# A change to a kernel

A Trainium2 kernel in raw Bass. Each change is traced through the code before it is run; then its result is given, and at the end why.

## The inputs

From the reference program:

~~~python
D_MODEL = 1024
BATCH = 1
SEQ = 512
DEPTH = 4
N_MIXERS = 3
EXPAND = 2
D_INNER = EXPAND * D_MODEL
CONF_KERNEL = 31
SHORT_KERNEL = 3
FOX_HEADS = 16
FOX_HEAD_DIM = D_INNER // FOX_HEADS
Q_BLOCK = 128
NORM_EPS = 1e-6
N_A = (DEPTH + 2) // 3
N_B = (DEPTH + 1) // 3
N_C = DEPTH // 3
DEPTH_2 = 1
HEAD_DIM = 64
N_HEADS_A = 8
N_IDX_HEADS = 8
IDX_DIM = 32
TOPK_TOKENS = 256
N_HEADS_B = 8
N_KV_GROUPS_B = 2
HEADS_PER_GROUP = N_HEADS_B // N_KV_GROUPS_B
CMP_BLOCK = 32
CMP_STRIDE = 16
CMP_HIDDEN = 128
SLC_BLOCK = 64
N_SLC_BLOCKS = 16
WINDOW = 512
FORCED_SCORE = 1.0e4
N_BUCKETS = 32
MAX_DISTANCE = 128
D_FF = 4 * D_MODEL
Q_BLOCK_A = 128
Q_BLOCK_B = 64
EPS = 1e-6
W_QA = N_HEADS_A * HEAD_DIM
W_KA = HEAD_DIM
W_VA = HEAD_DIM
W_QI = N_IDX_HEADS * IDX_DIM
W_KI = IDX_DIM
W_WI = N_IDX_HEADS
W_QB = N_HEADS_B * HEAD_DIM
W_KVB = 6 * N_KV_GROUPS_B * HEAD_DIM
W_GB = 3 * N_HEADS_B
W_GATE = 2 * D_MODEL
_drawn_inputs = setup_inputs
def setup_inputs(seed=0):
    out = dict(first_inputs(seed))
    for name, value in second_inputs(seed + 1).items():
        if name != "x":
            out[name + "_2"] = value
    return out
def setup_inputs(seed=0):
    import zlib
    import numpy as np
    out = dict(_drawn_inputs(seed))
    spreads = {}
    factors = {'a_conv_b': 3.935,
     'a_ln_b': 7.112,
     'b_q_norm': 3.692,
     'b_k_norm': 4.119,
     'norm_mix_2': 5.909,
     'cmp_pe_k_2': 8.0,
     'cmp_pe_v_2': 4.081,
     'norm_mlp_2': 3.504,
     'norm_final_2': 2.719}
    for name, (base, spread) in spreads.items():
        noise = np.random.default_rng([zlib.crc32(name.encode()), seed]).standard_normal(out[name].shape)
        drawn = base * np.exp(spread * noise) if base else spread * noise
        out[name] = __import__('jax').numpy.asarray(drawn.astype(out[name].dtype))
    for name, factor in factors.items():
        out[name] = (out[name] * factor).astype(out[name].dtype)
    return out
~~~

## The kernel

This version passes the check below. Parts that the changes do not touch are left out, as marked.

~~~python
from contextlib import ExitStack
import numpy as np
import concourse.bass as bass
from concourse import mybir
ALU = mybir.AluOpType
ACT = mybir.ActivationFunctionType
F32 = mybir.dt.float32
F32R = mybir.dt.float32r
P = 128
T = 512
NB = T // P
D = 1024
KD = D // P
E = 2048
# ... lines 15 to 18 left out
PAD = TAPS - 1
# ... lines 20 to 22 left out
NDIST = T + P
# ... lines 24 to 31 left out
class Queue:
    def __init__(self, sem):
        self.sem, self.n, self.ops, self.seen = sem, 0, [], {}
    def wait(self, *waits):
        for sem, value in flat(waits):
            if self.seen.get(sem, 0) < value:
                self.seen[sem] = value
                self.ops.append((None, sem, value))
    def do(self, fn, *waits):
        self.wait(*waits)
        self.n += 1
        self.ops.append((fn, self.sem, 1))
        return (self.sem, self.n)
# ... lines 45 to 47 left out
    def dma(self, out, in_, line, *waits):
        self.wait(*waits)
        line.n += 16
        self.ops.append((lambda e: e.dma_start(out, in_), line.sem, 16))
        return (line.sem, line.n)
# ... lines 53 to 65 left out
        self.t, self.free = t, []
# ... lines 67 to 70 left out
def build_program(nc, x, a_norm, a_w_in, a_conv_w, a_conv_b, a_ln_g, a_ln_b, a_w_out, b_norm,
# ... lines 72 to 75 left out
    with ctx:
        def sb(name, cols, dt=F32):
# ... lines 78 to 80 left out
        def line(name):
            return Line(sem(name))
        X = sb("X", KD * T)
        WR = sb("WR", 2 * 2048)
        HH = sb("HH", 8 * T, F32R)
        HL = sb("HL", 8 * T, F32R)
        WH = sb("WH", 2 * 2048, F32R)
        WL = sb("WL", 2 * 2048, F32R)
# ... lines 89 to 91 left out
        ident = sb("ident", P)
# ... lines 93 to 97 left out
        CW = sb("CW", 2 * 496)
        SM = sb("SM", 512)
        HT = sb("HT", 2 * T)
        SQ = sb("SQ", 2 * T)
        DG = sb("DG", 2 * T)
        AR = sb("AR", 21500)
        banks = [Bank(ctx.enter_context(nc.psum_tensor(f"ps{i}", [P, T], F32))) for i in range(8)]
        pe, dve, act, pool, sp = (Queue(sem(f"s_{n}")) for n in ("pe", "dve", "act", "pool", "sp"))
        l_ld = line("l_ld")
# ... lines 107 to 112 stand in the diff
            return ap.rearrange("p (a b) -> p a b", a=a)
        def xs(k):
            return X[:, k * T:(k + 1) * T]
        def ar(o, n=T):
            return AR[:, o:o + n]
        small_at = [0]
        def small(n):
            if small_at[0] + n > 512:
                small_at[0] = 0
            o = small_at[0]
            small_at[0] += n
            return SM[:, o:o + n]
        def mms(group, *waits):
            pe.wait(*waits)
            for n, (o, l, r, st, sp_) in enumerate(group):
                fn = lambda e, o=o, l=l, r=r, st=st, sp_=sp_: e.matmul(
                    o, l, r, start=st, stop=sp_, skip_group_check=True)
                if n == len(group) - 1:
                    return pe.do(fn)
                pe.quiet(fn)
        def transposes(group, *waits):
            pe.wait(*waits)
            for n, (o, i, idn) in enumerate(group):
                fn = lambda e, o=o, i=i, idn=idn: e.transpose(o, i, idn)
                if n == len(group) - 1:
                    return pe.do(fn)
                pe.quiet(fn)
        def activ(o, i, f, *waits, **kw):
            return act.do(lambda e: e.activation(o, i, f, **kw), *waits)
        def copy_a(o, i, *waits, **kw):
            return activ(o, i, ACT.Copy, *waits, **kw)
        def tt(q, o, a, b, op, *waits):
            return q.do(lambda e: e.tensor_tensor(o, a, b, op), *waits)
        def ts(q, o, a, s1, s2, op0, op1, *waits):
            if op1 is None:
                return q.do(lambda e: e.tensor_scalar(o, a, s1, None, op0), *waits)
            return q.do(lambda e: e.tensor_scalar(o, a, s1, s2, op0, op1), *waits)
        def stt(o, a, s, b, op0, op1, *waits):
            return dve.do(lambda e: e.scalar_tensor_tensor(o, a, s, b, op0, op1), *waits)
        def copy_v(o, i, *waits):
            return dve.do(lambda e: e.tensor_copy(o, i), *waits)
        def copy_p(o, i, *waits):
            return pool.do(lambda e: e.tensor_copy(o, i), *waits)
        specs = []
        def cols(w, *runs):
            specs.append(("in", w, runs))
# ... lines 159 to 164 left out
        def layer_a_chunks(j):
            for i in range(KE):
                cols(a_w_in[j], (i * P, P), (E + i * P, P))
            for i in range(KE // 2):
                cols(a_w_in[j], (2 * E + 256 * i, 256))
# ... lines 170 to 172 left out
        cols(b_w_in[0], (4 * E, 16))
        for i in range(KE // 2):
            cols(b_w_in[0], (3 * E + 256 * i, 256))
        for h in range(16):
            if h % 4 == 0:
                deep(b_w_in[0], 2 * E + h * P, 0)
                deep(b_w_in[0], 2 * E + h * P, 4)
            cols(b_w_in[0], (h * P, P), (E + h * P, P))
        for k in range(0, KE, 2):
            rows(b_w_out[0], k)
        for i in range(KE):
            cols(c_w_in[0], (2 * E + i * P, P), (i * P, P))
            cols(c_w_in[0], (E + i * P, P), (3 * E + i * P, P))
        for k in range(0, KE, 2):
            rows(c_w_out[0], k)
# ... lines 188 to 200 stand in the diff
        for i in range(8):
            cols(w2in, (2240 + 256 * i, 256))
        for quad in range(2):
            wide(w_branch_a[0], 512 * quad)
            wide(w_branch_b[0], 512 * quad)
        for k in range(0, KD, 2):
            rows(w_out[0], k)
        for i in range(16):
            cols(w_mlp_in[0], (256 * i, 256))
# ... lines 210 to 212 left out
        at = [0]
        def halves(kind, tile, i, width):
            t = tile[:, (i % 2) * 2048:(i % 2 + 1) * 2048]
            if kind == "in":
                t = t.rearrange("p (k c) -> p k c", k=8)
                if width <= 128:
                    return [t[:, :, 0:width]]
                return [t[:, :, 0:128], t[:, :, 128:width]]
            t = t.rearrange("p (k c) -> p k c", k=2 if kind == "out" else 4)
            if kind == "out":
# ... lines 223 to 226 left out
        def load(i):
            if i >= len(specs):
                return
            kind, w, what = specs[i]
# ... lines 231 to 233 left out
            c.width = 256
            if kind == "in":
                dst = slot.rearrange("p (k c) -> p k c", k=8)
                src = w.rearrange("(k p) n -> p k n", p=P)
                o = 0
                for c0, n in what:
                    c.landed = sp.dma(dst[:, :, o:o + n], src[:, :, c0:c0 + n], l_w[i % 2], before)
                    o += n
                c.width = o
            elif kind == "out":
                src = w.rearrange("(k p) n -> p k n", p=P)[:, what:what + 2, :]
                c.landed = sp.dma(slot.rearrange("p (k c) -> p k c", k=2), src, l_w[i % 2], before)
            else:
                c0, k0 = what if kind == "deep" else (what, 0)
                src = w.rearrange("(k p) n -> p k n", p=P)[:, k0:k0 + 4, c0:c0 + 512]
                c.landed = sp.dma(slot.rearrange("p (k c) -> p k c", k=4), src, l_w[i % 2], before)
        def split(i):
            if i >= len(specs):
                return
            c, kind = chunks[i], specs[i][0]
# ... lines 254 to 259 stand in the diff
                b = tt(pool, l, r, h, ALU.subtract, a, last)
                c.ready.append([a, b])
            c.taken = [a, b]
            load(i + 2)
        def next_chunk():
            i = at[0]
            at[0] += 1
            if i == 0:
                split(0)
            split(i + 1)
            return chunks[i]
        ready_h = [None] * 8
        def hs(tile, k, sl=slice(0, T)):
            return tile[:, k * T + sl.start:k * T + sl.stop]
        def gemm(c, half, o, *waits):
            group = []
            for k in range(8):
                for n, (w, h) in enumerate(((c.hi, HH), (c.hi, HL), (c.lo, HH))):
                    group.append((o, w[half][:, k, :], hs(h, k), k == 0 and n == 0, k == 7 and n == 2))
            pe.wait(c.ready[half], *waits)
# ... lines 280 to 292 stand in the diff
            if use_ln:
                t1 = activ(s, v, ACT.Ln, t0)
                t2 = activ(y, s, ACT.Exp, t1, scale=-0.5)
            else:
                t1 = activ(s, v, ACT.Sqrt, t0)
                t2 = dve.do(lambda e: e.reciprocal(y, s), t1)
            t3_ = tt(dve, a, y, v, ALU.mult, t2)
            t4 = tt(dve, b, a, y, ALU.mult, t3_)
            t5 = ts(dve, c, b, -0.5, 1.5, ALU.mult, ALU.add, t4)
            return r, tt(dve, r, y, c, ALU.mult, t5), t0
# ... lines 303 to 310 left out
        def column_sums(o, tile, first, last, *waits):
            return mms([(o[:, tb:tb + 1], tile[:, tb * P:(tb + 1) * P], ones[:, 0:1], first and tb == 0, last)
                        for tb in range(NB)], *waits)
        def diagonal(col, ready):
# ... lines 315 to 320 left out
        def spread(diag, o, *waits):
            i, dg, made = diag
            dg_free[i] = mms([(o, ones[:, :], dg, True, True)], made, *waits)
# ... lines 324 to 332 left out
        def normalise(g):
            st, bc = banks[6], banks[7]
            r, t, read = mean_square(st)
# ... lines 336 to 347 left out
        def project(nk, tile):
            slot_free = [h_free[0]] * 8
            c = None
            for k in range(nk):
                src, made = tile(k)
# ... lines 353 to 357 left out
                for n in range(8):
                    sl = slice(n * P, (n + 1) * P)
# ... lines 360 to 375 left out
        g1 = pool.do(lambda e: e.affine_select(out=ident[:, :], in_=ident[:, :], compare_op=ALU.not_equal, fill=1.0,
                                               base=0, pattern=[[-1, P]], channel_multiplier=1), g0)
        g2 = pool.do(lambda e: e.affine_select(out=SM0, in_=SM0, compare_op=ALU.is_ge, fill=NEG,
                                               base=0, pattern=[[-1, P]], channel_multiplier=1), g0)
# ... lines 380 to 414 left out
        table = ar(5400, 16)
# ... lines 416 to 430 left out
        b.free = [v2]
# ... lines 432 to 438 left out
        b1, b2 = banks[4], banks[6]
# ... lines 440 to 442 left out
        t1 = copy_v(gd[0:16, 0:T], b1[0:16, :], t)
        t2 = copy_v(gd[0:16, T:NDIST], b2[0:16, 0:P], t)
        b1.free, b2.free = [t1], [t2]
        scratch = nc.dram_tensor("bias_by_distance", (16, NDIST), F32).ap()
        bias_out = pool.dma(scratch, gd[0:16, :], l_b, t2)
        pool.wait(bias_out)
        VQ = sb("VQ", 1)
        bq_t = ts(dve, VQ[:, :], va["q_norm"], P ** -0.5, None, ALU.mult, None, v1)
        def layer_a(j):
# ... lines 452 to 531 left out
            def pump(n):
                while n > 0 and work:
                    try:
                        next(work[0])
                        n -= 1
                    except StopIteration:
                        work.pop(0)
            def statistics(behind):
                while stats["n"] < KE - behind and conv_done[min(stats["n"] + behind, KE - 1)] is not None:
# ... lines 541 to 543 left out
                    first = sums.free if i == 0 else None
# ... lines 545 to 561 left out
            for i in range(KE):
                c = next_chunk()
                bv, bg = banks[2 * (i % 2)], banks[2 * (i % 2) + 1]
# ... lines 565 to 604 left out
            r, t, read = rsqrt_small(var, NB, 1.0 / E, False, q)
            b0, b1 = banks[0], banks[1]
            q = tt(dve, mr, mu, r, ALU.mult, t, qm)
            t0 = spread(diagonal(r, t), b0[:, :], b0.free)
            t1 = spread(diagonal(mr, q), b1[:, :], b1.free)
# ... lines 610 to 621 left out
        LP = {}
        lp_free = {}
        def softmax_rows(key, logits, bias, n, at_, made, bank):
            p = LP["tiles"][at_][:, 0:n]
# ... lines 626 to 631 left out
        def layer_b():
            normalise(va["b_norm"])
            o = 0
            def take(n):
                nonlocal o
                o += n
                return ar(o - n, n)
            Z = [take(T) for _ in range(KE)]
            V = [take(NB * T) for _ in range(2)]
            PT = [take(1280) for _ in range(2)]
            LP["tiles"] = [take((i + 1) * P) for i in range(NB)]
            lp_free.clear()
            RAW = [take(T) for _ in range(2)]
            QN = [take(T) for _ in range(2)]
            KN = [take(T) for _ in range(2)]
            CB = [take(T) for _ in range(2)]
            NEGC = take(T)
            SELH = take(2 * P)
            LF = take(64)
            FB = take(16)
            tri = RAW[0]
            fb = pool.dma(FB, bass.AP(b_f_bias.tensor, 0, [[0, P], [1, 16]]), l_b2, h_free[0])
            g = pool.do(lambda e: e.memset(tri, 1.0), h_free[0])
            tri_ready = pool.do(lambda e: e.affine_select(out=tri[:, 0:P], in_=tri[:, 0:P], compare_op=ALU.is_ge,
                                                          fill=0.0, base=0, pattern=[[1, P]],
                                                          channel_multiplier=-1), g)
# ... lines 658 to 664 stand in the diff
                t1 = tt(dve, f[:, tb * 16:(tb + 1) * 16], b[:, tb * 16:(tb + 1) * 16], FB, ALU.add, t, fb)
            b.free = [t1]
            t2 = activ(ab, f, ACT.Abs, t1)
            t2 = activ(ex, ab, ACT.Exp, t2, scale=-1.0)
            t2 = activ(ab, ex, ACT.Ln, t2, bias=1.0)
            t3_ = ts(dve, mn, f, 0.0, None, ALU.min, None, t1)
            t4 = tt(dve, LF, mn, ab, ALU.subtract, t2, t3_)
            raw_free = [None, None]
            z_ready = [None] * KE
            for i in range(KE // 2):
                c = next_chunk()
                for half in range(2):
                    n = 2 * i + half
                    b = banks[n % 4]
                    t = gemm(c, half, b[:, :], b.free)
                    z_ready[n] = activ(Z[n], b[:, :], ACT.Silu, t)
                    b.free = [z_ready[n]]
                c.used = t
                if i == 1:
                    b = banks[6]
                    t = mms([(b[0:16, tb * P:T], LF[:, tb * 16:(tb + 1) * 16], tri[:, 0:T - tb * P],
                              tb == 0, tb == NB - 1) for tb in range(NB)], t4, tri_ready, b.free)
                    negc = copy_a(NEGC[0:16, :], b[0:16, :], t, scale=-1.0)
# ... lines 688 to 694 left out
            def values(h):
                s = (h // 4) % 2
                for part_ in range(2):
                    c = next_chunk()
                    for tb in range(NB):
                        b = banks[tb]
                        sl = slice(tb * P, (tb + 1) * P)
                        group = []
                        for kk in range(4):
                            k = 4 * part_ + kk
                            wh, wl = c.hi[kk // 2][:, kk % 2, :], c.lo[kk // 2][:, kk % 2, :]
# ... lines 706 to 728 left out
            def statistics(h):
# ... lines 730 to 735 left out
                rs, t, read = rsqrt_small(b[:, 0:8], 8, 1.0 / P, True, t)
# ... lines 737 to 778 left out
            def turn(h, i):
# ... lines 780 to 786 left out
                dst = PT[s][:, off[i]:off[i] + n]
# ... lines 788 to 834 left out
        def layer_c():
# ... lines 836 to 838 left out
            cs = [ar(o + i * T) for i in range(2)]
# ... lines 840 to 844 left out
            for i in range(KE):
# ... lines 846 to 848 left out
                b0, b1, b2, b3 = banks[4 * s:4 * s + 4]
                t0 = gemm(c, 0, b0[:, :], b0.free)
# ... lines 851 to 868 left out
        def second():
            normalise(va["norm_mix"])
            o = 0
            def take(n):
                nonlocal o
                o += n
                return ar(o - n, n)
            B = take(8 * T)
            QA = [take(T) for _ in range(4)]
            QB = [take(T) for _ in range(4)]
            KA = take(T)
            KS = [take(T) for _ in range(2)]
            KW = [take(T) for _ in range(2)]
            VAA = take(NB * 64)
            VS = take(NB * P)
            VW = take(NB * P)
            S = take(1280)
            PC = take(NB * 256)
            PCT = take(2 * T)
            CK = take(64)
            CV = take(P)
# ... lines 890 to 981 stand in the diff
            b = banks[2]
            t = gemm(c, 0, b[:, :], b.free)
            ka = copy_a(KA, b[:, :], t, done1)
# ... lines 985 to 1010 stand in the diff
                for h in range(8):
                    b = banks[4 + h % 4]
# ... lines 1013 to 1032 stand in the diff
                for rnd in range(16):
                    mt = {}
                    for i in (1, 2, 3):
                        n = (i + 1) * P
                        acc = S[:, off[i]:off[i] + n]
                        m = m8[i][rnd % 2]
                        mt[i] = dve.do(lambda e, m=m, acc=acc: e.max(m, acc), tok[i])
                        yield
                    for i in (1, 2, 3):
                        n = (i + 1) * P
                        acc = S[:, off[i]:off[i] + n]
                        m = m8[i][rnd % 2]
                        tok[i] = dve.do(lambda e, m=m, acc=acc: e.match_replace(acc, m, acc, -3.4e38), mt[i])
                        yield
                for i in (1, 2, 3):
                    n = (i + 1) * P
                    mr = MR[:, off[i]:off[i] + n]
                    mr_ready[i] = ts(dve, mr, S[:, off[i]:off[i] + n], -3.3e38, NEG, ALU.is_gt, ALU.mult, tok[i])
                    yield
            mr_ready = [None] * NB
            work = [best()]
            def pump(n):
                while n > 0 and work:
                    try:
                        next(work[0])
# ... lines 1058 to 1063 stand in the diff
                for half in range(2):
                    b = banks[half]
# ... lines 1066 to 1116 stand in the diff
                last = c0 - 16 * (ncmp - 1)
                bias = B3[:, :, last:c0 + 1:16][:, :, ::-1]
# ... lines 1119 to 1125 stand in the diff
                q = ts(dve, mx, mx, -1e29, None, ALU.max, None, q)
                q = tt(dve, pc, pc, mx.unsqueeze(2).broadcast_to([P, 8, ncmp]), ALU.subtract, q)
                q = activ(pc, pc, ACT.Exp, q)
                q = dve.do(lambda e, sm=sm, pc=pc: e.tensor_reduce(sm, pc, mybir.AxisListType.X, ALU.add), q)
# ... lines 1130 to 1144 stand in the diff
                u.p = []
                for i in range(NB):
                    n = (i + 1) * P
                    b = banks[4 + i % 2]
                    masked = u.masked and i > 0
                    group = [(b[:, 0:n], u.q[:, i * P:(i + 1) * P], u.k[:, 0:n], True, not masked)]
                    if masked:
                        group.append((b[:, 0:n], identr[:, :], MR[:, off[i]:off[i] + n], False, True))
                    t = mms(group, u.ready, mr_ready[i] if masked else None, idx_done, b.free)
                    bias = u.bias[:, 0:n][:, ::-1]
                    u.p.append(softmax_rows(i, b[:, 0:n], bias, n, u.at + i, [t, u.table], b))
                    u.read = b.free
                    pump(3)
                rinv = small(4)
                r = dve.do(lambda e: e.reciprocal(rinv, u.sums), [x[1] for x in u.p])
                if u.gate is not None:
                    r = tt(dve, rinv, rinv, u.gate, ALU.mult, r, g_ready)
                u.pn = [ts(pool, p, p, rinv[:, i:i + 1], None, ALU.mult, None, r) for i, (p, _) in enumerate(u.p)]
            pt_free = [None]
            def unit_weigh(u):
                ev = []
                def turn(i):
                    n = (i + 1) * P
                    b = banks[6 + i % 2]
                    t = transposes([(b[:, k * P:(k + 1) * P], u.p[i][0][:, k * P:(k + 1) * P], ident[:, :])
                                    for k in range(i + 1)], u.pn[i], b.free)
                    lp_free[u.at + i] = t
                    e = copy_a(PT[:, off[i]:off[i] + n], b[:, 0:n], t, pt_free[0])
                    b.free = [e]
                    ev.append(e)
                def pv(i):
                    ot = u.o[u.row:u.row + 64, i * P:(i + 1) * P]
                    group = []
                    if u.compressed:
                        r = 32 * (u.h % 4)
                        g = u.h // 4
                        group.append((ot, CV[r:r + 32, g * 64:(g + 1) * 64],
                                      PCT[r:r + 32, g * T + i * P:g * T + (i + 1) * P], i == 0, False))
                    for k in range(i + 1):
                        group.append((ot, u.v(k), PT[:, off[i] + k * P:off[i] + (k + 1) * P],
                                      u.first and i == 0 and k == 0 and not u.compressed, k == i))
                    return mms(group, ev[i], u.v_ready, cv, pct_ready, u.o.free if u.first else None)
                turn(0)
                turn(1)
                pv(0)
                turn(2)
                pv(1)
                turn(3)
                pv(2)
                t = pv(3)
                pt_free[0] = t
                if u.last:
                    u.out_ready = copy_v(u.dst, u.o[u.row:u.row + 64, :], t)
                    u.o.free = [u.out_ready]
            G3 = G.rearrange("p (b k) -> p k b", b=NB)
            units = []
            for h in range(8):
                for br in range(2):
                    u = Chunk()
                    u.h, u.row, g = h, 64 * (h % 2), h // 4
                    u.q = QB[h // 2][u.row:u.row + 64, :]
                    u.k = (KS, KW)[br][g][u.row:u.row + 64, :]
                    u.bias, u.table, u.masked = B[:, h * T:(h + 1) * T], b_ready, False
                    u.ready = [qb_ready, kk]
                    u.gate = G3[:, 8 * (br + 1) + h, :]
                    u.compressed, u.first, u.last = br == 0, br == 0, br == 1
                    u.v = lambda k, br=br, g=g: (VS, VW)[br][:, k * P + g * 64:k * P + (g + 1) * 64]
                    u.v_ready = [vs_ready, vw_ready]
                    u.o = banks[h % 2]
                    u.dst = QB[h // 2][u.row:u.row + 64, :]
                    units.append(u)
            for h in range(8):
                u = Chunk()
                u.h, u.row = h, 64 * (h % 2)
                u.q = QA[h // 2][u.row:u.row + 64, :]
                u.k = KA[u.row:u.row + 64, :]
                u.bias, u.masked = B[:, h * T:(h + 1) * T], True
                u.ready, u.gate = [qa_ready, ka], None
                u.compressed, u.first, u.last = False, True, True
                u.v = lambda k: VAA[:, k * 64:(k + 1) * 64]
                u.v_ready = [va_ready]
# ... lines 1226 to 1242 stand in the diff
            o = 16 * T
            GT = [take(T) for _ in range(16)]
            mix = [B[:, n * T:(n + 1) * T] for n in range(8)]
            over = [ob_ready, oa_ready, t_last]
            gt_ready = []
            for i in range(8):
                c = next_chunk()
                for half in range(2):
                    n = 2 * i + half
                    b = banks[n % 4]
                    t = gemm(c, half, b[:, :], b.free)
                    gt_ready.append(activ(GT[n], b[:, :], ACT.Sigmoid, t, over))
                    b.free = [gt_ready[-1]]
                c.used = t
            parts = []
            for br, (Q, ready) in enumerate(((QA, oa_ready), (QB, ob_ready))):
                for k in range(4):
                    s = br * 4 + k
                    a = copy_a(hs(HH, s), Q[k], ready, t)
                    parts.append([a, tt(dve if k % 2 else pool, hs(HL, s), Q[k], hs(HH, s), ALU.subtract, a, t)])
            mix_ready = [None] * 8
            for quad in range(2):
                for br in range(2):
                    c = next_chunk()
                    for n in range(4):
                        b = banks[4 * br + n]
                        half, cc = n // 2, (n % 2) * P
                        group = []
                        for k in range(4):
                            s = br * 4 + k
                            wh, wl = c.hi[half][:, k, cc:cc + P], c.lo[half][:, k, cc:cc + P]
# ... lines 1274 to 1304 left out
        def finish():
            r, t, read = mean_square(banks[6])
# ... lines 1307 to 1335 left out
        def _(eng):
            sp.play(eng)
        @block.tensor
        def _(eng):
            pe.play(eng)
        @block.vector
        def _(eng):
            dve.play(eng)
        @block.scalar
        def _(eng):
            act.play(eng)
        @block.gpsimd
        def _(eng):
# ... lines 1349 to 1353 left out
def kernel(**inputs):
# ... lines 1355 to 1358 left out
    for name in _INS:
        a = np.ascontiguousarray(inputs[name])
        arrays[f"in_{name}"] = a
        args.append(nc.dram_tensor(f"in_{name}", a.shape, mybir.dt.from_np(a.dtype), kind="ExternalInput").ap())
    onehot = np.zeros((33, NDIST), np.float32)
    ends = BUCKET_AT[1:] + [NDIST]
    for n, (first, end) in enumerate(zip(BUCKET_AT, ends)):
# ... lines 1366 to 1368 left out
    args.append(nc.dram_tensor("in_onehot", onehot.shape, mybir.dt.float32, kind="ExternalInput").ap())
    args.append(nc.dram_tensor("out_y", (1, T, D), mybir.dt.float32, kind="ExternalOutput").ap())
# ... lines 1371 to 1373 left out
~~~

## The check

Each version is built for the chip and then run in the instruction-level simulator with its race detector on. The run must end, and the outputs must be finite and agree with the reference within bounds. A version can fail by a data race, a semaphore race, a deadlock, NaN or inf, wrong values, a read of memory that it has not written, or a refusal by the build. The simulator fills memory that was never written with NaN and refuses most reads of bytes that still belong to an earlier tile.

## Change 1, to the kernel above

~~~diff
--- before.py
+++ after.py
@@ -107,6 +107,7 @@
         l_w = [line("l_w0"), line("l_w1")]
         l_b = line("l_b")
         l_b2 = line("l_b2")
+        l_b3 = line("l_b3")
         l_out = line("l_out")
         l_m = [line(f"l_m{i}") for i in range(4)]
         def t3(ap, a):
@@ -188,13 +189,13 @@
         layer_a_chunks(1)
         w2in = w_in[0]
         KV = 1448
-        cols(w2in, (KV, 256))
         cols(w2in, (640, 256))
         cols(w2in, (512, 64), (512, 64), (896, 32), (896, 32), (896, 32), (896, 32))
         cols(w2in, (KV + 384, 128), (576, 64), (928, 8))
+        cols(w2in, (KV, 256))
+        cols(w2in, (KV + 256, 128), (KV + 512, 128))
         cols(w2in, (936, 256))
         cols(w2in, (936 + 256, 256))
-        cols(w2in, (KV + 256, 128), (KV + 512, 128))
         cols(w2in, (KV + 640, 152))
         cols(w2in, (0, 256))
         cols(w2in, (256, 256))
@@ -254,6 +255,9 @@
             last = chunks[i - 2].used if i >= 2 else []
             raw = halves(kind, WR, i, c.width)
             c.hi, c.lo = halves(kind, WH, i, c.width), halves(kind, WL, i, c.width)
+            if kind == "in":
+                c.whole = [t[:, (i % 2) * 2048:(i % 2 + 1) * 2048].rearrange("p (k c) -> p k c", k=8)[:, :, 0:c.width]
+                           for t in (WH, WL)]
             c.ready = []
             for r, h, l in zip(raw, c.hi, c.lo):
                 a = copy_a(h, r, c.landed, last)
@@ -280,13 +284,14 @@
             for k in range(8):
                 last = mms(group[3 * k:3 * k + 3], ready_h[k])
             return last
-        def gemm_tokens(c, half, tb, o, *waits):
+        def gemm_tokens(c, tb, o, *waits):
             group = []
             sl = slice(tb * P, (tb + 1) * P)
+            wh, wl = c.whole
             for k in range(8):
-                for n, (h, w) in enumerate(((HH, c.hi), (HL, c.hi), (HH, c.lo))):
-                    group.append((o, hs(h, k, sl), w[half][:, k, :], k == 0 and n == 0, k == 7 and n == 2))
-            return mms(group, c.ready[half], ready_h, *waits)
+                for n, (h, w) in enumerate(((HH, wh), (HH, wl), (HL, wh))):
+                    group.append((o, hs(h, k, sl), w[:, k, :], k == 0 and n == 0, k == 7 and n == 2))
+            return mms(group, c.ready, ready_h, *waits)
         def rsqrt_small(src, n, scale, use_ln, *waits):
             v, s, y, a, b, c, r = (small(n) for _ in range(7))
             t0 = ts(dve, v, src, scale, EPS, ALU.mult, ALU.add, *waits)
@@ -658,7 +663,7 @@
             c = next_chunk()
             b = banks[5]
             for tb in range(NB):
-                t = gemm_tokens(c, 0, tb, b[:, tb * 16:(tb + 1) * 16], b.free)
+                t = gemm_tokens(c, tb, b[:, tb * 16:(tb + 1) * 16], b.free)
             c.used = t
             f, ab, ex, mn = take(64), take(64), take(64), take(64)
             for tb in range(NB):
@@ -890,92 +895,40 @@
             W2K, W2V = take(128), take(64)
             WI = take(NB * 8)
             G = take(NB * 24)
-            G4 = take(NB * 24)
             HK = take(64)
             HV = take(256)
             PEK = take(64)
             M8 = take(64)
             base = o
             PT = take(1280)
-            LP["tiles"] = [take((i % 4 + 1) * P) for i in range(8)]
+            LP["tiles"] = [take((i % 4 + 1) * P) for i in range(12)]
             lp_free.clear()
-            top = o
-            o = base
-            W1 = take(4096)
-            pes = take(128)
             o = base
             QI = [take(T) for _ in range(2)]
             KI = take(T)
             RL = [take(T) for _ in range(2)]
-            KC, VC = S[:, 0:T], S[:, T:2 * T]
+            pes = [take(P) for _ in range(2)]
+            W1 = [B[:, i * 2048:(i + 1) * 2048] for i in range(2)]
+            KC, VC = PC, PCT
             off = [0, 128, 384, 768]
             done1 = [h_free[0], x_ready]
-            def table_load(h0, *waits):
-                src = bass.AP(scratch.tensor, h0 * NDIST, [[1, P], [NDIST, 8], [1, T]])
-                return pool.dma(t3(B, 8), src, l_b, bias_out, *waits)
-            b_ready = table_load(8, done1)
-            def hidden_in(w1, pe_, ln, *waits):
-                src = w1[0].rearrange("(l d) n -> d l n", d=64)
-                w3 = W1.rearrange("p (l n) -> p l n", l=32)
-                pool.dma(w3[0:64, :, :], src, ln, *waits)
-                pool.dma(w3[64:128, :, :], src, ln)
-                return pool.dma(pes[0:32, 0:64], pe_[0], ln)
-            w_k = hidden_in(w1_k, pe_k, l_m[1], done1)
-            pool.dma(W2K[:, 0:64], w2_k[0], l_m[2])
-            pool.dma(W2K[:, 64:128], w2_k[0], l_m[2])
-            w2_ready = pool.dma(W2V, w2_v[0], l_m[2])
-            c = next_chunk()
-            t0 = gemm(c, 0, banks[0][:, :], banks[0].free)
-            kc = copy_v(KC, banks[0][:, :], t0)
-            banks[0].free = [kc]
-            c.used = t1 = gemm(c, 1, banks[1][:, :], banks[1].free)
-            vc = copy_v(VC, banks[1][:, :], t1)
-            banks[1].free = [vc]
-            hz = [pool.do(lambda e: e.memset(HK, 0.0), done1), pool.do(lambda e: e.memset(HV, 0.0), done1),
-                  pool.do(lambda e: e.memset(PC, 0.0), done1)]
-            def compress(src, src_ready, w_ready, dst):
-                b = banks[4]
-                w3 = W1.rearrange("p (l n) -> p l n", l=32)
-                t = transposes([(b[0:64, 64:96], pes[0:32, 0:64], ident[0:32, 0:32])], w_ready, b.free)
-                e = copy_v(PEK[0:64, 0:32], b[0:64, 64:96], t)
-                b2 = banks[5]
-                t = mms([(b2[:, 0:1], w3[0:64, l, :], PEK[0:64, l:l + 1], l == 0, l == 31) for l in range(32)],
-                        e, b2.free)
-                cst = small(1)
-                cs = copy_v(cst, b2[:, 0:1], t)
-                b2.free = [cs]
-                b.free = [e]
-                ge = []
-                t = []
-                bg = [b, banks[6]]
-                for g in range(2):
-                    sl = slice(64 * g, 64 * g + 64)
-                    t.append(mms([(bg[g][:, 0:31], w3[sl, l, :], src[sl, l:l + 481:16], l == 0, l == 31)
-                                  for l in range(32)], src_ready, bg[g].free))
-                for g in range(2):
-                    for d_ in dst[g]:
-                        ge.append(activ(d_, bg[g][:, 0:31], ACT.Gelu_apprx_tanh, t[g], cs, hz, bias=cst))
-                    bg[g].free = ge[-1:]
-                return ge, t
-            gk, t = compress(KC, kc, w_k, [[HK[:, 0:31]], [HK[:, 32:63]]])
-            w_v = hidden_in(w1_v, pe_v, l_m[3], t)
-            b = banks[5]
-            t = mms([(b[:, 0:64], W2K, HK, True, True)], gk, w2_ready, b.free)
-            ck = copy_v(CK, b[:, 0:64], t)
-            b.free = [ck]
-            gv, comp = compress(VC, vc, w_v, [[HV[:, g * 128 + r * 32:g * 128 + r * 32 + 31] for r in range(4)]
-                                              for g in range(2)])
-            b = banks[5]
-            t = mms([(b[:, g * 64:(g + 1) * 64], HV[:, g * 128:(g + 1) * 128], W2V, g == 0, True) for g in range(2)],
-                    gv, w2_ready, b.free)
-            cv = copy_v(CV, b[:, 0:128], t)
-            b.free = [cv]
+            def table_load(h0, first, n, ln, *waits):
+                src = bass.AP(scratch.tensor, (h0 + first) * NDIST, [[1, P], [NDIST, n], [1, T]])
+                return pool.dma(t3(B, 8)[:, first:first + n, :], src, ln, bias_out, *waits)
+            w_ready = []
+            for n, (w1_, pe_) in enumerate(((w1_k, pe_k), (w1_v, pe_v))):
+                pool.dma(t3(W1[n], 16), w1_[0].rearrange("(l p) n -> p l n", p=P), l_m[1 + n], done1)
+                w_ready.append(pool.dma(pes[n][0:16, :], pe_[0].rearrange("(l e) d -> l (e d)", e=2), l_m[1 + n]))
+            pool.dma(W2K[:, 0:64], w2_k[0], l_m[3])
+            pool.dma(W2K[:, 64:128], w2_k[0], l_m[3])
+            w2_ready = pool.dma(W2V, w2_v[0], l_m[3])
+            hz = [pool.do(lambda e: e.memset(HK, 0.0), done1), pool.do(lambda e: e.memset(HV, 0.0), done1)]
             c = next_chunk()
             qi = []
             for half in range(2):
                 b = banks[half]
                 t = gemm(c, half, b[:, :], b.free)
-                qi.append(copy_a(QI[half], b[:, :], t, comp, gv))
+                qi.append(copy_a(QI[half], b[:, :], t, done1))
                 b.free = [qi[-1]]
             c.used = t
             c = next_chunk()
@@ -985,26 +938,41 @@
             b.free = [ka]
             b = banks[3]
             c.used = t = gemm(c, 1, b[:, :], b.free)
-            ki = copy_a(KI, b[:, :], t, comp, gv)
+            ki = copy_a(KI, b[:, :], t, done1)
             b.free = [ki]
             c = next_chunk()
-            b = banks[0]
-            for tb in range(NB):
-                t = gemm_tokens(c, 0, tb, b[:, tb * P:(tb + 1) * P], b.free)
-            vs_ready = copy_v(VS, b[:, :], t)
-            b.free = [vs_ready]
-            b = banks[1]
-            for tb in range(NB):
-                t = gemm_tokens(c, 1, tb, b[:, tb * 72:(tb + 1) * 72], b.free)
+            vs_ready, va_ready, wi = [], [], []
+            for pair in range(2):
+                b = banks[pair]
+                for tb in (2 * pair, 2 * pair + 1):
+                    t = gemm_tokens(c, tb, b[:, (tb % 2) * 200:(tb % 2 + 1) * 200], b.free)
+                bv = b[:, 0:400].rearrange("p (b c) -> p b c", b=2)
+                two = slice(2 * pair, 2 * pair + 2)
+                vs_ready.append(copy_v(t3(VS, NB)[:, two, :], bv[:, :, 0:128], t, done1))
+                va_ready.append(copy_v(t3(VAA, NB)[:, two, :], bv[:, :, 128:192], t))
+                wi.append(ts(dve, t3(WI, NB)[:, two, :], bv[:, :, 192:200], 8 ** -0.5 * 32 ** -0.5, None,
+                             ALU.mult, None, t))
+                b.free = wi[-1:]
             c.used = t
-            bv = b[:, 0:288].rearrange("p (b c) -> p b c", b=NB)
-            va_ready = copy_v(t3(VAA, NB), bv[:, :, 0:64], t)
-            wi = ts(dve, t3(WI, NB), bv[:, :, 64:72], 8 ** -0.5 * 32 ** -0.5, None, ALU.mult, None, t)
-            b.free = [wi]
+            c = next_chunk()
+            kv_ready = []
+            for half, dst in enumerate((KC, VC)):
+                b = banks[2 + half]
+                t = gemm(c, half, b[:, :], b.free)
+                e = []
+                for g in range(2):
+                    rows_ = slice(64 * g, 64 * g + 64)
+                    q = copy_a if half else copy_v
+                    e.append(q(dst[0:64, g * T:(g + 1) * T], b[rows_, :], t, done1))
+                    e.append(q(dst[64:128, g * T:(g + 1) * T - 1], b[rows_, 1:T], t, done1))
+                kv_ready.append(e)
+                b.free = e
+            c.used = t
             rl_free = [None, None]
             s_ready = [None] * NB
-            n_rl = 0
-            for i in range(NB):
+            n_rl = [0]
+            idx_done = []
+            def index(i):
                 n = (i + 1) * P
                 acc = S[:, off[i]:off[i] + n]
                 q = None
@@ -1013,20 +981,22 @@
                     pp = 32 * (h % 4)
                     t = mms([(b[:, 0:n], QI[h // 4][pp:pp + 32, i * P:(i + 1) * P], KI[pp:pp + 32, 0:n], True, True)],
                             qi, ki, b.free)
-                    s = n_rl % 2
-                    n_rl += 1
+                    s = n_rl[0] % 2
+                    n_rl[0] += 1
                     r = activ(RL[s][:, 0:n], b[:, 0:n], ACT.Relu, t, rl_free[s])
                     b.free = [r]
                     wcol = WI[:, i * 8 + h:i * 8 + h + 1]
                     if h == 0:
-                        q = ts(dve, acc, RL[s][:, 0:n], wcol, None, ALU.mult, None, r, wi, comp)
+                        q = ts(dve, acc, RL[s][:, 0:n], wcol, None, ALU.mult, None, r, wi, done1)
                     else:
                         q = stt(acc, RL[s][:, 0:n], wcol, acc, ALU.mult, ALU.add, r, q)
                     rl_free[s] = q
                 s_ready[i] = pool.do(lambda e, a=acc[:, i * P:n]: e.affine_select(
                     out=a, in_=a, compare_op=ALU.is_ge, fill=-3e38, base=0, pattern=[[-1, P]],
                     channel_multiplier=1), q)
-            idx_done = [t, q, r]
+                idx_done[:] = [t, q, r]
+            index(0)
+            index(1)
             def best():
                 m8 = {i: [M8[:, 16 * i:16 * i + 8], M8[:, 16 * i + 8:16 * i + 16]] for i in (1, 2, 3)}
                 tok = {i: s_ready[i] for i in (1, 2, 3)}
@@ -1058,6 +1028,18 @@
                         n -= 1
                     except StopIteration:
                         work.pop(0)
+            kk = []
+            c = next_chunk()
+            for half, K in enumerate((KS, KW)):
+                b = banks[2 + half]
+                t = gemm(c, half, b[:, :], b.free)
+                q = copy_v if half else copy_a
+                e = [q(K[0][0:64, :], b[0:64, :], t, done1), q(K[1][64:128, :], b[64:128, :], t, done1),
+                     q(K[0][64:128, :], b[0:64, :], t, done1), q(K[1][0:64, :], b[64:128, :], t, done1)]
+                kk.append(e)
+                b.free = e
+            c.used = t
+            index(2)
             qb_ready = []
             for j in range(2):
                 c = next_chunk()
@@ -1066,51 +1048,64 @@
                     t = gemm(c, half, b[:, :], b.free)
                     qb_ready.append(copy_a(QB[2 * j + half], b[:, :], t, done1, scale=0.125))
                     b.free = [qb_ready[-1]]
-                    pump(5)
                 c.used = t
-            kk = []
+                if j == 0:
+                    index(3)
+            pump(6)
             c = next_chunk()
-            for half, K in enumerate((KS, KW)):
-                b = banks[2 + half]
-                t = gemm(c, half, b[:, :], b.free)
-                e = [copy_a(K[0][0:64, :], b[0:64, :], t, done1), copy_a(K[1][64:128, :], b[64:128, :], t, done1),
-                     copy_a(K[0][64:128, :], b[0:64, :], t, done1), copy_a(K[1][0:64, :], b[64:128, :], t, done1)]
-                kk.append(e)
-                b.free = e
-                pump(5)
+            vw_ready, g_ready = [], []
+            for pair in range(2):
+                b = banks[2 + pair]
+                for tb in (2 * pair, 2 * pair + 1):
+                    t = gemm_tokens(c, tb, b[:, (tb % 2) * 152:(tb % 2 + 1) * 152], b.free)
+                bv = b[:, 0:304].rearrange("p (b c) -> p b c", b=2)
+                two = slice(2 * pair, 2 * pair + 2)
+                vw_ready.append(copy_a(t3(VW, NB)[:, two, :], bv[:, :, 0:128], t, done1))
+                g_ready.append(activ(t3(G, NB)[:, two, :], bv[:, :, 128:152], ACT.Sigmoid, t, done1))
+                b.free = g_ready[-1:]
             c.used = t
-            c = next_chunk()
-            b = banks[0]
-            for tb in range(NB):
-                t = gemm_tokens(c, 0, tb, b[:, tb * P:(tb + 1) * P], b.free)
-            vw_ready = copy_v(VW, b[:, :], t, done1)
-            b.free = [vw_ready]
-            b = banks[1]
-            for tb in range(NB):
-                t = gemm_tokens(c, 1, tb, b[:, tb * 24:(tb + 1) * 24], b.free)
-            c.used = t
-            g_ready = activ(G, b[:, 0:96], ACT.Sigmoid, t, done1)
-            b.free = [g_ready]
-            qa_ready = []
-            for j in range(2):
-                c = next_chunk()
-                for half in range(2):
-                    b = banks[2 + half]
-                    t = gemm(c, half, b[:, :], b.free)
-                    qa_ready.append(copy_a(QA[2 * j + half], b[:, :], t, done1, scale=0.125))
-                    b.free = [qa_ready[-1]]
-                    pump(5)
-                c.used = t
+            def compress(n, src, dst):
+                b, b2 = banks[4], banks[5]
+                w3 = t3(W1[n], 16)
+                t = transposes([(b[:, 64:80], pes[n][0:16, :], ident[0:16, 0:16])], w_ready[n], b.free)
+                e = copy_v(PEK[:, 16 * n:16 * n + 16], b[:, 64:80], t)
+                b.free = [e]
+                src3 = t3(src, 2)
+                t1 = mms([(b[:, 0:62], w3[:, l, :], src3[:, :, 2 * l:2 * l + 481:16], l == 0, l == 15)
+                          for l in range(16)], kv_ready[n], b.free)
+                t = mms([(b2[:, 0:1], w3[:, l, :], PEK[:, 16 * n + l:16 * n + l + 1], l == 0, l == 15)
+                         for l in range(16)], e, b2.free)
+                cst = small(1)
+                cs = copy_v(cst, b2[:, 0:1], t)
+                b2.free = [cs]
+                ge = [activ(d_, b[:, g * 31:g * 31 + 31], ACT.Gelu_apprx_tanh, t1, cs, hz, bias=cst)
+                      for g in range(2) for d_ in dst[g]]
+                b.free = ge[-1:]
+                return ge, t
+            gk, t = compress(0, KC, [[HK[:, 0:31]], [HK[:, 32:63]]])
+            gv, comp = compress(1, VC, [[HV[:, g * 128 + r * 32:g * 128 + r * 32 + 31] for r in range(4)]
+                                        for g in range(2)])
+            b_ready = table_load(8, 0, 8, l_b, comp)
+            hp = pool.do(lambda e: e.memset(PC, 0.0), comp)
+            b = banks[6]
+            t = mms([(b[:, 0:64], W2K, HK, True, True)], gk, w2_ready, b.free)
+            ck = copy_v(CK, b[:, 0:64], t)
+            b.free = [ck]
+            b = banks[7]
+            t = mms([(b[:, g * 64:(g + 1) * 64], HV[:, g * 128:(g + 1) * 128], W2V, g == 0, True) for g in range(2)],
+                    gv, w2_ready, b.free)
+            cv = copy_v(CV, b[:, 0:128], t)
+            b.free = [cv]
             B3 = t3(B, 8)
             pct_ready = []
-            for i in range(NB):
+            pc_ready = [None] * NB
+            def compressed(i):
                 ncmp = 8 * i + 7
                 for h in range(8):
                     pp = 64 * (h % 2)
                     g = h // 4
                     b = banks[4 + 2 * (i % 2) + h % 2]
-                    t = mms([(b[:, (h // 2) * 32:(h // 2) * 32 + ncmp],
-                              QB[h // 2][pp:pp + 64, i * P:(i + 1) * P],
+                    t = mms([(b[:, (h // 2) * 32:(h // 2) * 32 + ncmp], QB[h // 2][pp:pp + 64, i * P:(i + 1) * P],
                               CK[pp:pp + 64, g * 32:g * 32 + ncmp], True, True)], qb_ready, ck, b.free)
                 pc = PC[:, i * 256:(i + 1) * 256].rearrange("p (h c) -> p h c", h=8)[:, :, 0:ncmp]
                 c0 = 128 * i + 96
@@ -1119,7 +1114,7 @@
                 for half in range(2):
                     b = banks[4 + 2 * (i % 2) + half]
                     bl = b[:, 0:128].rearrange("p (h c) -> p h c", h=4)[:, :, 0:ncmp]
-                    q = tt(dve, pc[:, half::2, :], bl, bias[:, half::2, :], ALU.add, t, b_ready, hz)
+                    q = tt(dve, pc[:, half::2, :], bl, bias[:, half::2, :], ALU.add, t, b_ready, hp)
                     b.free = [q]
                 mx, sm, rv = small(8), small(8), small(8)
                 q = dve.do(lambda e, mx=mx, pc=pc: e.tensor_reduce(mx, pc, mybir.AxisListType.X, ALU.max), q)
@@ -1130,15 +1125,31 @@
                 q = ts(dve, sm, sm, 1e-30, None, ALU.max, None, q)
                 q = dve.do(lambda e, rv=rv, sm=sm: e.reciprocal(rv, sm), q)
                 q = tt(dve, rv, rv, G[:, i * 24:i * 24 + 8], ALU.mult, q, g_ready)
-                q = tt(dve, pc, pc, rv.unsqueeze(2).broadcast_to([P, 8, ncmp]), ALU.mult, q)
+                pc_ready[i] = tt(dve, pc, pc, rv.unsqueeze(2).broadcast_to([P, 8, ncmp]), ALU.mult, q)
+            def turned(i):
                 b = banks[2 + i % 2]
                 t = transposes([(b[:, g * P:(g + 1) * P], PC[:, i * 256 + g * P:i * 256 + (g + 1) * P], ident[:, :])
-                                for g in range(2)], q, b.free)
+                                for g in range(2)], pc_ready[i], b.free)
                 e = copy_a(PCT.rearrange("p (g t) -> p g t", g=2)[:, :, i * P:(i + 1) * P],
-                           b[:, 0:256].rearrange("p (g t) -> p g t", g=2), t, done1)
+                           b[:, 0:256].rearrange("p (g t) -> p g t", g=2), t, comp)
                 b.free = [e]
                 pct_ready.append(e)
-                pump(4)
+            qa_ready = []
+            for j in range(2):
+                c = next_chunk()
+                for half in range(2):
+                    b = banks[half]
+                    t = gemm(c, half, b[:, :], b.free)
+                    qa_ready.append(copy_a(QA[2 * j + half], b[:, :], t, done1, scale=0.125))
+                    b.free = [qa_ready[-1]]
+                    if half == 0:
+                        if j:
+                            turned(0)
+                            turned(1)
+                        compressed(2 * j)
+                        compressed(2 * j + 1)
+                c.used = t
+                pump(6)
             def unit_scores(u):
                 u.sums = small(4)
                 LP["sums"] = [u.sums[:, i:i + 1] for i in range(4)]
@@ -1226,17 +1237,22 @@
                 u.o = banks[h % 2]
                 u.dst = QA[h // 2][u.row:u.row + 64, :]
                 units.append(u)
-            for n in range(len(units) + 1):
+            for n in range(len(units) + 2):
+                if n == 1:
+                    turned(2)
+                    turned(3)
+                if n == 8:
+                    a_table = [table_load(0, 0, 4, l_b2, units[7].read, pct_ready)]
                 if n == 16:
+                    a_table.append(table_load(0, 4, 4, l_b3, units[15].read, pct_ready))
                     pump(10 ** 6)
-                    a_table = table_load(0, units[15].read, pct_ready, b_ready)
                 if n < len(units):
-                    units[n].at = 4 * (n % 2)
+                    units[n].at = 4 * (n % 3)
                     if n >= 16:
-                        units[n].table = a_table
+                        units[n].table = a_table[(n - 16) // 4]
                     unit_scores(units[n])
-                if n >= 1:
-                    unit_weigh(units[n - 1])
+                if n >= 2:
+                    unit_weigh(units[n - 2])
             t_last = pt_free[0]
             ob_ready = [units[2 * h + 1].out_ready for h in range(8)]
             oa_ready = [units[16 + h].out_ready for h in range(8)]
~~~

### Trace

1. The hunks in order.
 - `l_b3`: one new DMA semaphore line.
 - Chunk specs: the eight K/V/index chunks in front of `(KV + 640, 152)` are reordered.
 - `split`: adds `c.whole`, views of WH/WL with all columns of a chunk.
 - `gemm_tokens`: drops `half`, streams the whole width, waits on all of `c.ready`.
 - Layer B forget gate: adapts the call.
 - `second()` setup: G4 and the old W1/pes go, 12 score tiles instead of 8, W1 now in B, KC/VC now PC/PCT, `table_load` takes ranges and a line.
 - Projections: V, A and index weights share banks 0/1; KC/VC are stacked with a shifted copy; `index(i)` becomes a function.
 - KS/KW, QB, VW/G and compress are moved; compress contracts over 128 rows with 16 steps.
 - `compressed`/`turned` are split and interleaved with QA.
 - Unit loop: lag 2, tiles `n % 3`, A-table in two DMAs on `l_b2` and `l_b3`.

2. Do chunks still meet their consumers? Specs now run (640,256); the 64/64/32x4 one; (KV+384,128),(576,64),(928,8); (KV,256); KV+256/KV+512; 936; 1192; (KV+640,152); 0; 256. Code takes QI; KA/KI; VS/VAA/WI; KC/VC; KS/KW; QB twice; VW/G; QA twice. Each agrees, and every block sets `c.used` before the next `next_chunk()`.

3. `c.whole` at width 200: `halves` gives 0:128 and 128:200 of the same 256-wide rows, and `split` writes hi and lo for both. The whole view reads 0:200, after `c.ready` with both entries. At width 16 there is one half and the columns are 0:16. The three products remain hi·hi, hi·lo, lo·hi. The output `(tb % 2) * 200` ends at 400 fp32, inside a bank of 512; 304 for VW. Does the second block's start flag hurt the first? The Trainium skill's PSUM page says it clears bits over the bank, not data, and the first group is already complete. Closed.

4. AR space: B 4096, QA 6144, QB 8192, KA 8704, KS 9728, KW 10752, VAA 11008, VS 11520, VW 12032, S 13312, PC 14336, PCT 15360, CK 15424, CV 15552, W2K/W2V 15744, WI 15776, G 15872, HK 15936, HV 16192, PEK 16256, M8 16320 = base. PT ends at 17600 and the tiles add 3 x 1280 = 3840, giving 21440. AR has 21500 columns: 86000 bytes against 85760 used. The second layout, QI 17344, KI 17856, RL 18880, pes 19136, fits.

5. Compression algebra. `(l p) n` with p=128 puts row 128l+p at partition p, so token 2l + p//64 and dimension p%64. KC rows 0:64 hold token t, rows 64:128 hold t+1 (`b[rows_, 1:T]`, 511 columns). The read `2*l:2*l+481:16` gives 31 positions; at l=15 they are 30..510. The unwritten upper column 511 is never touched. pes as `l (e d)` transposed gives pe[2l+e, d] at partition 64e+d, which matches. Output is 2 x 31 = 62 columns, split at `g * 31`. The output is 2-D while the moving operand is [128, 2, 31]; element counts agree. Whether the builder insists on equal ranks is not shown.

6. Bank 4 in compress: the transpose writes 64:80, `e` copies it out, `b.free = [e]`, then the 62-column group waits it. Gelu reads wait t1 and cs; `b.free = ge[-1:]` guards the second call. Bank 5 is released by cs. Banks 6 and 7 follow `index`'s frees. Closed.

7. Does anything overwrite W1, KC, VC while read? The 8-head table DMA into B waits `comp`, the last matmul group of the second compress. Matmuls complete in program order per the skill's TensorE page, so both compress calls are covered. `hp` zeroes PC after `comp`, and `compressed` waits `hp`. The PCT copy waits `comp` too. The W1 loads wait `done1`, as does the first write by DVE, ACT and pool. S's first write now waits `done1`, no longer `comp`, which is right since KC/VC left S. W1 and pes share one line, but the wait is on the total of both.

8. Index and `best()`. The generator body starts at the first `next`, where `tok` reads `s_ready`. The first pump is `pump(6)` after the QB loop, and `index(3)` ran at j == 0. So `s_ready[1..3]` are set. `idx_done[:]` holds index(3)'s tokens when units read it. Banks 4..7 are guarded by `b.free`, RL slots by `rl_free`.

9. Tiles and PT overlap QI, KI, RL, pes. Score matmuls wait `idx_done` (last PE, DVE and ACT use), and pes reads precede them on PE. Tile writes follow those matmuls. The bodies of `softmax_rows` are left out; its `lp_free` use is keyed by `u.at + i`.

10. KC copies on DVE with a move of 64 partitions, start 64 to start 0 and back: one input, starts at quadrant edges. KS/KW do the same across ACT and DVE, one engine per bank, and `b.free = e` lists all four. No cross-engine read of one bank arises. VS/VAA/WI are all DVE and VW/G all ACT.

11. `compressed(i)`: i=0 uses banks 4,5, i=1 uses 6,7, i=2 again 4,5 after DVE's `b.free`. QA uses banks 0/1 and `turned` uses 2/3, freed by `g_ready`. Calls: turned(0), turned(1) at j=1; turned(2), turned(3) at n=1. The first `unit_weigh` is at n=2, so `pct_ready` then holds all four.

12. Unit loop. Unit n takes tile set n % 3; unit n-3 was weighed at iteration n-1 and set `lp_free` before scores n. For n=3: weigh(0) ran at n=2. Last: n=25 weighs 23, so `t_last` is the last PT read. Output copies over QB/QA rows come later than before relative to scores, so no q is lost.

13. A-table. At n=8 heads 0..3 of B are rewritten after `units[7].read`; units 0..7 are exactly heads 0..3. `compressed` reads of B precede `pct_ready`. At n=16 heads 4..7 follow `units[15].read`. Units 16..19 take entry 0, 20..23 entry 1. Did dropping `b_ready` from the waits open a hole? The units' softmax waited `u.table`, so it is implied. Separate lines keep the two loads from filling each other's counts; `l_b2`'s earlier user `fb` was awaited in layer B.

14. Could a cycle form? Every wait names an operation emitted earlier, and each queue plays in emission order. Pool blocking on `units[7].read` depends only on earlier pool work. `small` wraps at 512, while the one extra unit of lag needs no `small` value in `unit_weigh`.

15. No fault found. The riskiest access is the reuse of B for W1 and of PC/PCT for KC/VC, closed by the `comp` waits on the table load, `hp` and the PCT copy. The remaining doubt is the builder's view of the 3-D moving operand and the unseen `softmax_rows`. The forecast is a pass.

Verdict before the run: it passes the check (chance of passing: 88 in 100).

### Result

The version passed the check.

## Why change 1 passed

A near version failed with a data race:

~~~text
PsumBankConflict: PSUM bank conflict (core 0): Activation READ(ps2) and the earlier DVE READ(ps2) both use PSUM bank 2, partitions 0-31, and nothing orders them: the earlier instruction is DVE instruction #1608 and engine Activation is only synchronized with DVE instructions through #1605.
Prior Instruction I-17472 : DVE TensorCopy wait:S[s_pe]>=2718 out=[dt.float32@AR_set+1384704:[[21500, 64], [1, 512]]] in=[dt.float32@ps2_set:[[512, 64], [1, 512]]]  update:S[s_dve]++1
Current Instruction I-20604 : ACT Activation wait:S[s_pe]>=2718 out=[dt.float32@AR_set+8704:[[21500, 64], [1, 512]]] in=[dt.float32@ps2_set:[[512, 64], [1, 512]], 0, 1, 0] func=ActivationFunctionType.Copy  update:S[s_act]++1
~~~

From that version to this one:

~~~diff
--- before.py
+++ after.py
@@ -108,4 +108,5 @@
         l_b = line("l_b")
         l_b2 = line("l_b2")
+        l_b3 = line("l_b3")
         l_out = line("l_out")
         l_m = [line(f"l_m{i}") for i in range(4)]
@@ -1033,6 +1034,7 @@
                 b = banks[2 + half]
                 t = gemm(c, half, b[:, :], b.free)
-                e = [copy_a(K[0][0:64, :], b[0:64, :], t, done1), copy_a(K[1][64:128, :], b[64:128, :], t, done1),
-                     copy_v(K[0][64:128, :], b[0:64, :], t, done1), copy_v(K[1][0:64, :], b[64:128, :], t, done1)]
+                q = copy_v if half else copy_a
+                e = [q(K[0][0:64, :], b[0:64, :], t, done1), q(K[1][64:128, :], b[64:128, :], t, done1),
+                     q(K[0][64:128, :], b[0:64, :], t, done1), q(K[1][0:64, :], b[64:128, :], t, done1)]
                 kk.append(e)
                 b.free = e
@@ -1243,5 +1245,5 @@
                     a_table = [table_load(0, 0, 4, l_b2, units[7].read, pct_ready)]
                 if n == 16:
-                    a_table.append(table_load(0, 4, 4, l_m[0], units[15].read, pct_ready))
+                    a_table.append(table_load(0, 4, 4, l_b3, units[15].read, pct_ready))
                     pump(10 ** 6)
                 if n < len(units):
~~~

The place most likely to break was the KS/KW block, where each bank feeds four copies that all start on the same matmul token `t`. `q = copy_v if half else copy_a` gives bank 2 to ScalarE alone and bank 3 to VectorE alone, so one in-order queue does all the reads of a bank. `b.free = e` then makes the next writer wait for all four.

The near version split each bank between the engines: `copy_a(K[0][0:64, :], b[0:64, :], t, done1)` beside `copy_v(K[0][64:128, :], b[0:64, :], t, done1)`. Its message names this pair. Both read `ps2` and wait only on `S[s_pe]>=2718`. Column 8704 is KS[0], and 1384704 = 64 x 21500 + 8704 is the same column at partition 64. ScalarE was synchronized with VectorE only through #1605, and the read was #1608.

The message states the rule: two engines may not use one bank and the same partitions unordered, reads included. The Trainium skill's PSUM page agrees and reports `PSUM_COLLISION` for a ScalarE read with a VectorE read in one bank and quadrant. The near version was not run on a chip. The changes to `l_b3` are not what its message concerns.

The buffer reuse is closed separately: `comp` guards B, PC and PCT before they are overwritten.

The trace in hindsight. The forecast was right. Step 10 decided it: "one engine per bank", with "No cross-engine read of one bank arises", is the property that the near version lacked. Step 15 ranked the reuse of B, PC and PCT as the riskiest access instead; the `comp` waits do close it.

Step 1 is false in "the eight K/V/index chunks": seven stand before `(KV + 640, 152)`.

Step 14 is false in "depends only on earlier pool work": `units[7].read` also hangs on that unit's score matmuls on PE, all emitted earlier.

The pass settles that the build takes the 3-D moving operand of step 5 and that the simulator met no fault in `softmax_rows`, whose body is left out and on which steps 9, 12 and 13 partly rested.

To carry over. When copies out of one PSUM bank are shared between ScalarE and VectorE to balance load, check that no two of them on different engines read the same bank and quadrant on the same matmul token alone; splitting by bank keeps each bank on one queue.
